# A change to a kernel

A Trainium2 kernel in raw Bass. Each change is traced through the code before it is run; then its result is given, and at the end why.

## The inputs

From the reference program:

~~~python
D_MODEL = 1024
BATCH = 1
SEQ = 512
DEPTH = 1
CHUNK = 64
CONV_CH = D_MODEL
CONV_WIDTH = 31
SG_WIDTH = D_MODEL
SG_HEADS = 8
SG_HEAD_DIM = SG_WIDTH // SG_HEADS
SG_BLOCK = 128
N_GROUPS = 4
EXPERTS_PER_GROUP = 8
N_EXPERTS = N_GROUPS * EXPERTS_PER_GROUP
TOP_K = 2
D_EXPERT = D_MODEL // 2
EXPERT_BLOCK = 256
IN_COLS = 2 * CONV_CH + 2 * SG_WIDTH + 2 * D_MODEL
EPS = 1e-6
N_HEADS_A = 8
HEAD_DIM_A = 64
N_IDX_HEADS = 16
IDX_DIM = 64
TOPK_MAX = 256
N_HEADS_B = 8
QK_NOPE_DIM = 64
QK_ROPE_DIM = 32
V_DIM_B = 64
Q_LORA = 384
KV_LORA = 256
D_MIX = N_HEADS_A * HEAD_DIM_A + N_HEADS_B * V_DIM_B
D_FF = 2816
ROPE_THETA = 10000.0
Q_BLOCK = 128
PROJ_SIZES = (
    N_HEADS_A * HEAD_DIM_A,
    HEAD_DIM_A,
    HEAD_DIM_A,
    N_IDX_HEADS * IDX_DIM,
    IDX_DIM,
    N_IDX_HEADS,
    Q_LORA,
    KV_LORA,
    QK_ROPE_DIM,
)
D_PROJ = sum(PROJ_SIZES)
_drawn_inputs = setup_inputs
def setup_inputs(seed=0):
    out = dict(first_inputs(seed))
    for name, value in second_inputs(seed + 1).items():
        if name != "x":
            out[name + "_2"] = value
    return out
def setup_inputs(seed=0):
    import zlib
    import numpy as np
    out = dict(_drawn_inputs(seed))
    spreads = {}
    factors = {'conv_ln_g': 2.897,
     'sg_ln_g': 3.708,
     'sg_ln_b': 3.307,
     'b_sg': 4.55,
     'b_router_group': 3.818,
     'b_router_expert': 4.312,
     'g_q_lat_2': 5.801,
     'g_kv_lat_2': 3.269,
     'g_ffn2_2': 3.158}
    for name, (base, spread) in spreads.items():
        noise = np.random.default_rng([zlib.crc32(name.encode()), seed]).standard_normal(out[name].shape)
        drawn = base * np.exp(spread * noise) if base else spread * noise
        out[name] = __import__('jax').numpy.asarray(drawn.astype(out[name].dtype))
    for name, factor in factors.items():
        out[name] = (out[name] * factor).astype(out[name].dtype)
    return out
~~~

## The kernel

This version passes the check below. Parts that the changes do not touch are left out, as marked.

~~~python
from contextlib import ExitStack
import numpy as np
import concourse.bass as bass
from concourse import mybir
P = 128
T = 512
TT = T // P
D = 1024
KT = D // P
EPS = 1e-6
CONV_W = 31
PAD = CONV_W - 1
HEADS_SG = 8
DVE_CONV = 6
N_OWN = D // P - DVE_CONV
SG_CHUNK = 64
GROUPS, PER_GROUP = 4, 8
EXPERTS = GROUPS * PER_GROUP
D_EXP = 512
TOP = 2
CAP, CAP_BITS = 64, 6
PASSES = (TOP * T) // CAP + EXPERTS
FF = 2816
FT = FF // P
HALF = D // 2
HALF_T = T // 2
BIG = 1.0e5
NEG = -1.0e30
FAR = -3.0e38
MARK = -3.3e38
AWAY = 99.0
HA, HDA, HI, HB = 8, 64, 16, 8
NOPE, ROPE, VB = 64, 32, 64
QL, KVL = 384, 256
C_QA, C_KA, C_VA, C_QI = 0, 512, 576, 640
C_KI, C_WI, C_CQ, C_CKV, C_KR = 1664, 1728, 1744, 2128, 2384
NARROW = 384
TOPK = 128
RAW, SPLIT = 4, 2
WSLOTS = 3
CK, CN = 2, 512
F32 = mybir.dt.float32
F32R = mybir.dt.float32r
I32 = mybir.dt.int32
ALU = mybir.AluOpType
ACT = mybir.ActivationFunctionType
AX = mybir.AxisListType
C_IN, G_IN, N_IN = 0, 0, 12
C_SGO, G_SGO = 48, 12
C_CVO, G_CVO = 56, 14
C_WO, G_WO = 64, 16
C_UP = [72, 186]
G_UP = [18, 38]
N_UP = 11
C_DN = [116, 230]
G_DN = [29, 49]
C_MIX, G_MIX, N_MIX = 158, 31, 5
C_MO, G_MO = 178, 36
PRODUCTS = ("A11B11", "S3T3", "A12B21", "S2T2", "A22T4", "S1T1", "S4B22")
QUARTERS = {0: (0, 0), 2: (1, 0), 6: (1, 1)}
# ... lines 61 to 67 stand in the diff
K_CB = 640
K_IOTA = 1152
K_TOK = 1216
K_HALF = 1220
K_CA = 1224
K_SA, K_CBT, K_SB = K_CA + T, K_CA + 2 * T, K_CA + 3 * T
K_N = K_CA + 4 * T
K_Q = K_N
K_I2 = K_Q + P + 2 * T
K_ALL = K_I2 + T
def constants():
    c = np.zeros((P, K_ALL), np.float32)
    p = np.arange(P)
    c[:, K_ID:K_ID + P] = np.eye(P)
    c[:, K_ONE:K_ONE + P] = 1
    c[:, K_UP:K_UP + P] = p[:, None] < p[None, :]
    def rotation(starts, half):
        m = np.zeros((P, P), np.float32)
        for s in starts:
            for j in range(half):
                m[s + half + j, s + j] = -1
                m[s + j, s + half + j] = 1
        return m
    c[:, K_RA:K_RA + P] = rotation((0, HDA), HDA // 2)
    c[:, K_RB:K_RB + P] = rotation((NOPE,), ROPE // 2)
    c[:, K_CB + 384:K_CB + 512] = np.where(p[None, :] <= p[:, None], 0, NEG)
    c[:, K_IOTA:K_IOTA + 64] = np.arange(64)
    c[:, K_TOK:K_TOK + TT] = p[:, None] + P * np.arange(TT)
    c[:, K_HALF] = p // CAP
    def angles(dim):
        inv = np.float32(10000.0) ** (-np.arange(0, dim, 2, dtype=np.float32) / np.float32(dim))
        return np.arange(T, dtype=np.float32)[None, :] * inv.astype(np.float32)[:, None]
    a = angles(HDA)[p % (HDA // 2)]
    c[:, K_CA:K_CA + T], c[:, K_SA:K_SA + T] = np.cos(a), np.sin(a)
    b = angles(ROPE)[p % (ROPE // 2)]
    rope = ((p >= NOPE) & (p < NOPE + ROPE))[:, None]
    c[:, K_CBT:K_CBT + T] = np.where(rope, np.cos(b), 1)
    c[:, K_SB:K_SB + T] = np.where(rope, np.sin(b), 0)
    c[:, K_Q:K_Q + P] = rotation(range(0, P, ROPE), ROPE // 2)
    c[:, K_Q + P:K_Q + P + T], c[:, K_Q + P + T:K_I2] = np.cos(b), np.sin(b)
    c[:, K_I2:K_ALL] = 2 * np.arange(T)
    return c
def program(nc, A, out):
    with ExitStack() as ctx:
        def sb(name, n, dt=F32):
            return ctx.enter_context(nc.sbuf_tensor(name, [P, n], dt))
        def sem(name):
            return ctx.enter_context(nc.semaphore(name))
        NR = GROUPS + EXPERTS
        const = sb("const", K_N)
        vec = sb("vec", 432)
        wr_ = sb("w_router", KT * NR + NR)
        scatter_row = sb("scatter_row", PASSES + 4, I32)
        sched = sb("schedule", 2 * PASSES + 3 + EXPERTS, I32)
        e_int = sb("expert_of_pass", 2 * PASSES, I32)
        mix_gain = sb("mix_gain", 8)
        g_cur = [sb(f"gather_now{b}", 1, I32) for b in range(2)]
        s_cur = [sb(f"scatter_now{b}", 1, I32) for b in range(2)]
        pos_i = sb("slot_of_token", TT * TOP, I32)
        row_gain = sb("gathered_row_gain", 8)
        gather_row = sb("gather_row", PASSES + 4, I32)
        eps_t = sb("eps", 3)
        sb("up_to_a_boundary", 5)
        xT_ = sb("xT", KT * T)
        raw_ = sb("w_raw", RAW * CK * CN)
        with nc.sbuf_tensor("expert_down_third", [P, 2 * SPLIT * CK * CN], F32) as wd3_:
            pass
        whi_ = sb("w_hi", SPLIT * CK * CN, F32R)
        wlo_ = sb("w_lo", SPLIT * CK * CN, F32R)
        stat_mean = sb("stat_mean", T)
        stat_std = sb("stat_std", T)
        eps_col = eps_t[:, 0:1]
        sq_ = sb("sq", 2 * T)
        junk = sb("unused_squares", T)
        def tiles(t, n=T):
            return t[:, :].rearrange("p (k n) -> p k n", n=n)
        xT, sq = tiles(xT_), tiles(sq_)
        raw = raw_[:, :].rearrange("p (s k n) -> p s k n", s=RAW, k=CK)
        whi = whi_[:, :].rearrange("p (s k n) -> p s k n", s=SPLIT, k=CK)
        wlo = wlo_[:, :].rearrange("p (s k n) -> p s k n", s=SPLIT, k=CK)
# ... lines 148 to 172 left out
        with ExitStack() as c1:
# ... lines 174 to 178 left out
            with ExitStack() as c2:
# ... lines 180 to 182 left out
                dx_ = c2.enter_context(nc.sbuf_tensor("down_operands", [P, DSLOTS * 4 * HALF_T], F32R))
# ... lines 184 to 202 left out
        dxh, dxl = (dx_[:, :].rearrange("p (s f k n) -> p s f k n", s=DSLOTS, f=2, k=CK)[:, :, f] for f in range(2))
# ... lines 204 to 251 left out
        w_lo = sem("w_lo_ready")
        w_used = sem("w_used")
# ... lines 254 to 301 left out
        def square(eng, src, gain=1.0):
            if cnt["sq_act"] >= 2:
                eng.wait_ge(sq_u, cnt["sq_act"] - 1)
            eng.activation(sq[:, cnt["sq_act"] % 2, :], src, ACT.Square, scale=gain).then_inc(sq_r, 1)
            cnt["sq_act"] += 1
        def squares(eng, src, tile_wait, n=KT, gain=None):
            for k in range(n):
                tile_wait(k)
                square(eng, src[:, k, :], 1.0 if gain is None else gain[:, k:k + 1])
# ... lines 311 to 328 left out
        def rows_ready(eng, stage, half, t):
            if stage % 2 and half and t != 1:
                eng.wait_ge(x1_r, rows_before(stage, 1) + (1 if t else 2))
            elif stage % 2 or t == TT - 1:
# ... lines 333 to 335 left out
        def turn_half(eng, bt, half, ready=None, ts=range(TT)):
            for t in ts:
                if ready is not None:
# ... lines 339 to 352 left out
        def square_row(eng, out, src, total):
            eng.wait_ge(rsq_r, cnt["rsq"])
            eng.activation(out, src, ACT.Square, accum_out=total).then_inc(rsq_r, 1)
# ... lines 356 to 395 left out
        def load_chunk(eng, c, slot, src, second=None, n2=0):
            if not isinstance(c, int) or c >= RAW:
                eng.wait_ge(w_lo, c - RAW + 1)
            if second is None:
                eng.dma_start(raw[:, slot, :, :], src).then_inc(w_raw[slot], 16)
            else:
                eng.dma_start(raw[:, slot, :, 0:CN // 2], src).then_inc(w_raw[slot], 16)
                eng.dma_start(raw[:, slot, :, CN // 2:CN], second).then_inc(w_raw2[slot], 16)
        def split_hi(eng, c0, k, i=0, step=0, up=None, n=CN):
            slot = (c0 + k) % RAW
            eng.wait_ge(w_raw[slot], 16 * ((c0 + k) // RAW + 1) + i * (16 * step // RAW))
            if up is not None:
                eng.wait_ge(w_raw2[slot], 16 * (up // RAW + 1) + i * (16 * step // RAW))
            if step or c0 + k >= SPLIT:
                eng.wait_ge(w_used, c0 + k - SPLIT + 1 + i * step)
            eng.activation(whi[:, (c0 + k) % SPLIT, :, 0:n], raw[:, slot, :, 0:n], ACT.Copy).then_inc(w_hi, 1)
        def split_lo(eng, c0, k, i=0, step=0, n=CN):
            slot, s = (c0 + k) % RAW, (c0 + k) % SPLIT
            eng.wait_ge(w_hi, c0 + k + 1 + i * step)
            eng.tensor_tensor(wlo[:, s, :, 0:n], raw[:, slot, :, 0:n], whi[:, s, :, 0:n].bitcast(F32),
                              ALU.subtract).then_inc(w_lo, 1)
# ... lines 417 to 420 left out
        def mul_chunk(eng, c0, k, g, kts, xh, xl, first, last, i=0, step=0, ms=range(4)):
            s = (c0 + k) % SPLIT
            eng.wait_ge(w_lo, c0 + k + 1 + i * step)
# ... lines 424 to 428 left out
            mm.then_inc(w_used, 1)
        def mul_group(eng, c0, g, xh, xl, i=0, step=0):
            if step or g >= 2:
                eng.wait_ge(evac[g % 2], seen(g) - 1 + i * (step // 8))
            for k in range(4):
                mul_chunk(eng, c0, k, g, (2 * k, 2 * k + 1), xh, xl, k == 0, k == 3, i, step)
# ... lines 435 to 456 left out
        def stat(o, t=None):
            return small[:, o:o + TT] if t is None else small[:, o + t:o + t + 1]
        def row(name, n):
            src = A[name]
            src = src.rearrange("o h q -> o (h q)") if len(src.shape) == 3 else src
            return src.to_broadcast([P, n])
        def x1_ready(eng, half, t):
            rows_ready(eng, 0, half, t)
        def sp_vectors(sp):
            for name, (o, n) in at.items():
                src = A[name]
                src = src.rearrange("(k p) -> k p", p=P) if len(src.shape) == 1 else \
                    src.rearrange("o (k p) -> (o k) p", p=P)
                sp.dma_start(vec_rows[o % P:o % P + n, o // P, :], src).then_inc(vec_in, 16)
# ... lines 471 to 530 left out
        def mul_rows(eng, c, g, kts, xh, xl, first, last):
            s = c % SPLIT
            eng.wait_ge(w_lo, c + 1)
# ... lines 534 to 542 left out
            mm.then_inc(w_used, 1)
        def pe_block1(pe):
# ... lines 545 to 577 left out
            def turn_rows(src, t):
                b = (4, 6, 0, 2)[t]
                for k in range(KT):
                    mm = pe.transpose(psum[:, b + k // 4, (k % 4) * P:(k % 4 + 1) * P], src[:, k, t * P:(t + 1) * P], ident)
# ... lines 582 to 611 left out
            def first_chunk():
                s = C_IN % SPLIT
                pe.wait_ge(w_lo, C_IN + 1)
# ... lines 615 to 619 left out
                mm.then_inc(w_used, 1)
# ... lines 621 to 691 left out
        def act_block1(act):
            def read_group(g):
                act.wait_ge(w_used, C_IN + 4 * g + 4)
# ... lines 695 to 721 left out
            def square_rows(src, i, mean, sum_):
# ... lines 723 to 725 left out
                act.activation(row_squares, src[:, t, :], ACT.Square, bias=stat(mean, t), accum_out=stat(sum_, t)).then_inc(
# ... lines 727 to 823 left out
        def dve_block1(dve):
# ... lines 825 to 845 left out
            def read_glu(g):
                dve.wait_ge(w_used, C_IN + 4 * g + 4)
# ... lines 848 to 853 left out
            done = [0]
            def convolve(n):
                for i in range(done[0], min(done[0] + n, KT * (CONV_W - 1))):
# ... lines 857 to 866 left out
                done[0] += n
# ... lines 868 to 895 left out
            def read_gated(g, name, gate_):
                dve.wait_ge(w_used, 4 * g + 4)
# ... lines 898 to 972 left out
        def residual_rows(dve, stage, half, used, scale=None, ts=range(TT)):
            g = ROWS_G[stage] + half
            for t in ts:
                if t < TT - 1:
                    dve.wait_ge(row_done, (TT - 1) * (stage + half) + stage // 2 + t + 1)
                else:
                    dve.wait_ge(w_used, used)
                rows = rows_tok[:, t, half * HALF:half * HALF + HALF]
                if scale is None:
# ... lines 982 to 986 left out
        moe = {n: sem("moe_" + n) for n in (
            "h_tok", "h_dram", "routed", "table",
            "tables", "x_t", "x", "gu", "act", "prod", "h_t", "h", "y", "pass", "done", "begun", "sums", "drained", "pair", "prepared", "hot", "spread", "gu_half")}
# ... lines 990 to 1036 left out
        def expert_rows(name, e, k):
            src = A[name].rearrange("o e (h p k) n -> (o e) p h k n", p=P, k=k)
            return src[e] if isinstance(e, int) else src[bass.ds(e, 1)].rearrange("o p h k n -> p (o h) k n")
        def load_gate_up(sp, e, b, hs=(0, 1)):
            for h in hs:
                landed = (w_gu, w_gu2)[h]
                for w, name in enumerate(("w_expert_gate", "w_expert_up")):
                    src = A[name].rearrange("o e (h p k) n -> (o e) h p k n", p=P, k=KT // 2)
                    src = src[e, h] if isinstance(e, int) else src[bass.ds(e, 1), h].rearrange("o p k n -> p (o k) n")
                    sp.dma_start(wgu[b][:, w, h * KT // 2:(h + 1) * KT // 2, :], src).then_inc(landed[b], 16)
# ... lines 1047 to 1057 left out
        def sp_moe(sp):
            sp.wait_ge(w_used, C_WO)
# ... lines 1060 to 1064 left out
            sp.wait_ge(w_used, C_WO + 8)
# ... lines 1066 to 1074 left out
            def end_of(i, b):
                o = S_END + WSLOTS * i + b
                place = sched[0:1, o:o + 1] if isinstance(i, int) else sched[0:1, bass.ds(o, 1)]
# ... lines 1078 to 1095 left out
            sp.wait_ge(moe["done"], 1)
# ... lines 1097 to 1103 left out
        def logits_part(pe, k):
            if k < 4:
                pe.wait_ge(xt_a, k + 1)
            elif k % 2 == 0:
# ... lines 1108 to 1116 left out
        def pe_moe(pe):
# ... lines 1118 to 1141 left out
            def turn(n, b):
                pe.wait_ge(gathered[b], 16 * (n // 2 + 1) if isinstance(n, int) else n * 8 + (16 - 8 * b))
                if not isinstance(n, int) or n >= 2:
# ... lines 1145 to 1148 left out
            def gate_up(n, b, w, halfway, turns):
                for k in range(KT):
                    if k == KT // 2:
                        if halfway is not None:
# ... lines 1153 to 1161 left out
            def down(n, b, w):
# ... lines 1163 to 1168 left out
            def turns_of(n):
                return pe.value_load(sched[0:1, n:n + 1] if isinstance(n, int) else sched[0:1, bass.ds(S_TURN + n, 1)],
                                     min_val=0, max_val=EXPERTS // WSLOTS)
            def slot_of(n):
                return pe.value_load(sched[0:1, S_SLOT + n:S_SLOT + n + 1] if isinstance(n, int)
# ... lines 1174 to 1193 left out
            def second_half(n, b):
                turns, slot = turns_of(n), slot_of(n)
                def down_of(w):
                    pe.wait_ge(w_dn[w], turns * 16 + 16)
                    down(n, b, w)
                pe.wait_ge(moe["h"], n + 1)
                if not isinstance(n, int) or n >= 2:
# ... lines 1201 to 1214 left out
            pe.sem_inc(moe["pass"], 1)
# ... lines 1216 to 1250 left out
        def act_moe(act):
# ... lines 1252 to 1267 left out
            def pass2(n, b):
                act.wait_ge(moe["gu"], n + 2)
                if not isinstance(n, int) or n >= 2:
# ... lines 1271 to 1293 left out
        def dve_moe(dve):
            dve.wait_ge(tables_in, 48)
            dve.tensor_tensor(both_gains, gain_of("norm_final_g"), gain_of("g_ffn1_2"), ALU.mult).then_inc(gain_r, 1)
            dve.wait_ge(w_lo, C_WO + 8)
# ... lines 1298 to 1416 left out
            def weighted(n, b):
                dve.wait_ge(moe["pass"], n + 2)
                if not isinstance(n, int) or n >= 2:
                    dve.wait_ge(scattered[b], (n - b) * 8)
                w = row_weight[:, n:n + 1] if isinstance(n, int) else row_weight[:, bass.ds(n, 1)]
# ... lines 1422 to 1437 left out
            n = last_pair(dve)
            h_in(n, 0)
            product(n + 1, 1)
            dve.sem_inc(moe["drained"], 1)
            for t in range(TT):
                sum_rows(dve, t)
        def sum_rows(dve, t):
            dve.wait_ge(y_in[t], 16)
            dve.tensor_tensor(rows_tok[:, t, :], y_tok[:, t, 0, :], rows_tok[:, t, :], ALU.add).then_inc(moe["pair"], 1)
            dve.wait_ge(moe["pair"], 2 * t + 1)
            dve.tensor_tensor(rows_tok[:, t, :], y_tok[:, t, 1, :], rows_tok[:, t, :], ALU.add).then_inc(moe["pair"], 1)
        def sum_last(dve, t):
            dve.wait_ge(moe["spread"], t + 1)
            dve.wait_ge(moe["pair"], 2 * t + 2)
            b = (4 + 2 * t) % 8
            if t < TT - 1:
                dve.tensor_tensor(rows_tok[:, t, :], psum[:, b:b + 2, :].rearrange("p b n -> p (b n)"), rows_tok[:, t, :],
                                  ALU.add).then_inc(moe["sums"], 1)
                return
            for q in range(2):
                cols = slice(q * T, q * T + T)
                dve.tensor_tensor(rows_tok[:, t, cols], psum[:, b + q, :], rows_tok[:, t, cols], ALU.add).then_inc(
                    moe["sums"], 1)
        def pool_moe(pool):
            pool.wait_ge(lg_u, KT)
            pool.memset(ar1[:, 24576:25600], 0.0).then_inc(idx_r, 1)
            pool.wait_ge(moe["tables"], 1)
            pool.wait_ge(moe["h_dram"], 16 * TT)
            def gather(n, b):
                if not isinstance(n, int) or n >= 2:
                    pool.wait_ge(moe["x_t"], n - 1)
                if isinstance(n, int) and n < 2:
                    now = gather_row[:, n:n + 1]
                    pool.sem_inc(idx_r, 1)
                else:
                    g = gather_row[:, n:n + 1] if isinstance(n, int) else gather_row[:, bass.ds(n, 1)]
                    now = g_cur[b][:, 0:1]
                    pool.tensor_copy(g_cur[b][:, :], g).then_inc(idx_r, 1)
                    pool.wait_ge(idx_r, 4 if isinstance(n, int) and n == 2 else 2 * n - 1)
                pool.sem_inc(moe["begun"], 1)
                pool.indirect_dma_start(xg[b], None, h_dram[:, :], bass.IndirectOffsetOnAxis(ap=now, axis=0),
                                        bounds_check=2 * T - 1, oob_is_err=False).then_inc(gathered[b], 16)
            def scatter(n, b):
                s = scatter_row[:, n:n + 1] if isinstance(n, int) else scatter_row[:, bass.ds(n, 1)]
                if not isinstance(n, int) or n >= 2:
                    pool.wait_ge(scattered[b], (n - b) * 8)
                pool.tensor_copy(s_cur[b][:, :], s).then_inc(idx_r, 1)
                pool.wait_ge(idx_r, 2 * n + 6)
                pool.wait_ge(moe["y"], n + 1)
                pool.sem_inc(moe["begun"], 1)
                pool.indirect_dma_start(y_dram[:, :], bass.IndirectOffsetOnAxis(ap=s_cur[b][:, 0:1], axis=0), y_row[b], None,
                                        bounds_check=2 * TOP * T - 1, oob_is_err=False).then_inc(scattered[b], 16)
            pool.wait_ge(moe["prepared"], 64)
            pool.wait_ge(idx_r, 1)
            gather(0, 0)
            gather(1, 1)
            gather(2, 0)
            pool.wait_ge(moe["tables"], 2)
            def two(i):
                for b in range(2):
                    gather(2 * i + 3 + b, 1 - b)
                    scatter(2 * i + b, b)
            two(0)
            total = pool.value_load(sched[0:1, S_END + EXPERTS - 1:S_END + EXPERTS], min_val=EXPERTS, max_val=PASSES)
            with pool.Fori(1, PASSES // 2) as i:
                with pool.If(i * 2 + 2 < total):
                    two(i)
            n = last_pair(pool)
            for b in range(2):
                pool.wait_ge(scattered[b], n * 8)
                pool.wait_ge(gathered[b], n * 8 + (32 - 16 * b))
            pool.sem_inc(moe["done"], 1)
            pool.wait_ge(moe["prepared"], 80)
            for b in range(2):
                pool.tensor_copy(token_col[:, b:b + 1], gather_row[:, bass.ds(n + b, 1)]).then_inc(idx_r, 1)
                pool.wait_ge(idx_r, 2 * n + 5 + 2 * b)
                pool.sem_inc(moe["begun"], 1)
                pool.tensor_scalar(hot_of[b], junk[:, :], const[:, K_HALF:K_HALF + 1], token_col[:, b:b + 1], ALU.add,
                                   ALU.is_equal).then_inc(idx_r, 1)
            pool.wait_ge(idx_r, 2 * n + 8)
# ... lines 1518 to 1524 stand in the diff
        dx_lo = sem("down_operand_lo_ready")
        first_kept = sem("down_first_product_kept")
        joined = sem("down_sums_joined")
        fscaled_r = sem("ffn_gate_scaled")
        fprod_r = sem("ffn_products_scaled")
        diag = ar3[:, 24576:25088]
        kept = sq_[:, :].rearrange("p (t n) -> p t n", t=2)
        row_junk = ar3[:, 8192:9216]
        over_root = stat_std[:, :].unsqueeze(1).to_broadcast([P, 2, T])
        def pair_size(m):
            return min(CK, N_UP - CK * m)
        def down_weights(j):
            return A[f"w{j + 1}_down_2"].rearrange("o (k e p) n -> p e (o k) n", e=2, p=P)
        def weight_quarter(down, m, e, half):
            return down[:, e, CK * m:CK * m + pair_size(m), half * CN:half * CN + CN]
        def term(j, n, m):
            return terms[j][n][:, CK * m:CK * m + pair_size(m), :]
        def weights_of(down, j, prod, m):
            if prod in QUARTERS:
                return weight_quarter(down, m, *QUARTERS[prod])
            return term(j, TERM_OF[prod], m)
        def raw_of_down(j, x):
            return raw[:, (C_DN[j] + x) % RAW, 0:pair_size(x % N_CH), :]
        def operand_of(x):
            prod, m = x // N_CH, x % N_CH
            ks, first, second = slice(CK * m, CK * m + pair_size(m)), slice(0, HALF_T), slice(HALF_T, T)
            return (act[:, ks, 0, first], act[:, ks, 0, second], act[:, ks, 1, first], s2[:, ks, :],
                    act[:, ks, 1, second], s1[:, ks, :], s4[:, ks, :])[prod]
        def down_slots(x):
            s, n = x % DSLOTS, pair_size(x % N_CH)
            third = hlo_[:, 4 * T:8 * T].rearrange("p (f k n) -> p f k n", f=2, k=CK)
            high, low = (whi[:, s], wlo[:, s]) if s < SPLIT else (third[:, 0], third[:, 1])
            return high[:, 0:n, :], low[:, 0:n, :], dxh[:, s, 0:n, :], dxl[:, s, 0:n, :]
        def sp_ffn(sp, j):
            gate = A[f"w{j + 1}_gate_2"].rearrange("o (k p) n -> p (o k) n", p=P)
            up = A[f"w{j + 1}_up_2"].rearrange("o (k p) n -> p (o k) n", p=P)
            down = A[f"w{j + 1}_down_2"].rearrange("o (k p) n -> p (o k) n", p=P)
            H = CN // 2
            def load_group(g, i=0, ks=range(4)):
                c = (g + 2 * i) * H
                cols = slice(c, c + H) if isinstance(c, int) else bass.ds(c, H)
                for k in ks:
                    load_chunk(sp, C_UP[j] + 4 * g + k + 8 * i, (C_UP[j] + k) % RAW, gate[:, 2 * k:2 * k + 2, cols],
                               up[:, 2 * k:2 * k + 2, cols])
            if j == 0:
                sp.wait_ge(moe["drained"], 1)
                load_group(0, ks=(0,))
                sp.wait_ge(moe["spread"], 1)
                load_group(0, ks=(1,))
                sp.wait_ge(moe["spread"], TT)
                load_group(0, ks=(2, 3))
                load_group(1)
            with sp.Fori(1 - j, N_UP // 2) as i:
                for g in range(2):
# ... lines 1579 to 1585 stand in the diff
                sp.dma_start(raw[:, (C_DN[j] + x) % RAW, 0:pair_size(m), :], weights_of(down, j, prod, m)).then_inc(
                    w_raw[(C_DN[j] + x) % RAW], 16)
            if j:
                sp.wait_ge(joined, 16)
# ... lines 1590 to 1614 stand in the diff
                k = g + 2 * i
                k = slice(k, k + 1) if isinstance(k, int) else bass.ds(k, 1)
                n = N_SUM_OPS * j + 4 * g + 8 * i
                a11, a12 = act[:, k, 0, 0:HALF_T], act[:, k, 1, 0:HALF_T]
                a21, a22 = act[:, k, 0, HALF_T:T], act[:, k, 1, HALF_T:T]
                pool.tensor_tensor(a21, a11, a21, ALU.subtract).then_inc(sums_r, 1)
                pool.wait_ge(sums_r, n + 1)
                pool.tensor_tensor(s2[:, k, :], a22, a21, ALU.add).then_inc(sums_r, 1)
                pool.wait_ge(sums_r, n + 2)
                pool.tensor_tensor(s4[:, k, :], s2[:, k, :], a12, ALU.subtract).then_inc(sums_r, 1)
                pool.tensor_tensor(s1[:, k, :], s2[:, k, :], a11, ALU.subtract).then_inc(sums_r, 1)
            token_sums(0)
            token_sums(1)
# ... lines 1628 to 1633 stand in the diff
                turn_half(pe, 4, 0, lambda t: pe.wait_ge(moe["sums"], max(t + 1, 2)))
                hold_clock(pe, 0, 2)
                def second_halves(t):
                    pe.wait_ge(lo_r, 4 * KT + 4)
                    pe.wait_ge(moe["sums"], TT + 1)
                first_group(pe, C_UP[j], G_UP[j], 4, second_halves, 3)
            else:
                first_group(pe, C_UP[j], G_UP[j], 6, lambda t: group_read(pe, G_MO + 1), 2)
            mul_groups(pe, C_UP[j] + 4, G_UP[j] + 1, N_UP - 1, hhi, hlo)
            banks = (4, 6, 0, 2, 4, 0, 2)
            group_read(pe, G_DN[j] - 2)
            for x in range(N_DN):
                prod, m = x // N_CH, x % N_CH
                if m == 0:
                    if prod == 2:
                        group_read(pe, G_DN[j] - 1)
                    if prod == 4:
                        pe.wait_ge(first_kept, j + 1)
                        pe.wait_ge(joined, 8 * j + 1)
                    if prod == 5:
                        pe.wait_ge(joined, 8 * j + 4)
                    if prod == 6:
                        pe.wait_ge(joined, 8 * j + 5)
                pe.wait_ge(w_lo, C_DN[j] + x + 1)
                pe.wait_ge(dx_lo, N_DN * j + x + 1)
                w_h, w_l, x_h, x_l = down_slots(x)
                n = pair_size(m)
                order = [(a, t) for t in range(2) for a in range(n)] if m == N_CH - 1 else \
                    [(a, t) for a in range(n) for t in range(2)]
                for a, t in order:
                    f, o = slice(t * P, t * P + P), psum[:, banks[prod] + t, :]
                    begin, end = m == 0 and a == 0, m == N_CH - 1 and a == n - 1
                    pe.matmul(o, x_h[:, a, f], w_h[:, a, :], start=begin, stop=False)
                    pe.matmul(o, x_l[:, a, f], w_h[:, a, :], start=False, stop=False)
                    mm = pe.matmul(o, x_h[:, a, f], w_l[:, a, :], start=False, stop=end)
                    if x == N_DN - 1 and t == 0:
                        mm.then_inc(row_done, 1)
                mm.then_inc(w_used, 1)
                if j == 0 and x == 6 * N_CH + 2:
                    group_read(pe, G_DN[0])
                    turn_half(pe, 4, 0)
        def act_ffn(act, j):
            def gate(g, i=0):
                act.wait_ge(fscaled_r, N_UP * j + g + 1 + 2 * i)
                act.activation(gated[:, g % 2, :, :], gated[:, g % 2, :, :], ACT.Silu).then_inc(fgate_r, 1)
            def group(g, i=0, step=0, ks=range(4)):
                for k in ks:
                    if k == 3 and g:
                        gate(g - 1, i)
                    split_hi(act, C_UP[j] + 4 * g, k, i, step, up=16 + 4 * N_UP * j + 4 * g + k)
            group(0, ks=(0,))
            if j == 0:
                for t in range(TT):
                    if t == TT - 1:
                        act.wait_ge(gain_r, 2)
                        turned_high(act, 4, 4, both_gains, range(4))
                    act.wait_ge(moe["sums"], t + 1 if t < TT - 1 else TT + 1)
                    square_row(act, row_junk, rows_tok[:, t, :], stat(X_SQ, t))
                group(0, ks=(1,))
                act.wait_ge(rsq_r, cnt["rsq"])
                act.activation(stat(X_INV), stat(X_SQ), ACT.Sqrt, bias=eps_col, scale=1.0 / D).then_inc(rroot_r, 1)
                group(0, ks=(2,))
                turned_high(act, 4, 4, both_gains, range(4, KT))
                for t in range(TT):
                    if t == 2:
                        group(0, ks=(3,))
                    act.wait_ge(x3_r, t + 1)
                    square_row(act, row_junk, rows_tok[:, t, :], stat(V_SQ, t))
                act.wait_ge(rsq_r, cnt["rsq"])
                act.activation(stat(V_INV), stat(V_SQ), ACT.Sqrt, bias=eps_col, scale=1.0 / D).then_inc(rroot_r, 1)
            else:
                square_half(act, 2, 1, range(TT - 1))
                group(0, ks=(1,))
                square_half(act, 2, 1, (TT - 1,))
                root_of_halves(act, 5)
                group(0, ks=(2,))
                turned_high(act, 6, 4, gain_of("g_ffn2_2"), range(4, KT))
                group(0, ks=(3,))
            group(1, ks=(0, 1))
            group(1, ks=(2, 3))
# ... lines 1714 to 1717 left out
            for x in range(N_DN):
                prod, m = x // N_CH, x % N_CH
                w_h, _, x_h, _ = down_slots(x)
                r = C_DN[j] + x
                act.wait_ge(w_raw[r % RAW], 16 * (r // RAW + 1))
                act.wait_ge(w_used, C_DN[j] + (x - 1 if x < SPLIT else x - 2 if x >= DSLOTS else 0))
# ... lines 1724 to 1731 left out
                if x == N_CH + 2:
                    act.wait_ge(w_used, C_DN[j] + N_CH)
# ... lines 1734 to 1736 left out
                if j == 0 and x == 6 * N_CH + 4:
                    act.wait_ge(w_lo, C_DN[0] + 6 * N_CH)
                    turned_high(act, 5, 4, gain_of("g_mix_2"), range(4))
        def dve_ffn(dve, j):
            def scaled(g, i=0):
                dve.wait_ge(w_used, C_UP[j] + 4 * g + 4 + 8 * i)
                b = 4 * ((G_UP[j] + g) % 2)
                dve.tensor_tensor(gated[:, g % 2, :, :], psum[:, b:b + 2, :], over_root, ALU.mult).then_inc(fscaled_r, 1)
            def products(g, i=0):
# ... lines 1746 to 1750 left out
                kt = slice(kt, kt + 2) if isinstance(kt, int) else bass.ds(kt, 2)
                dve.tensor_tensor(act_tiles[:, kt, :], gated[:, g % 2, :, :], psum[:, b:b + 2, :],
                                  ALU.mult).then_inc(evac[g % 2], 1)
            def group(g, i=0, step=0):
                for k in range(4):
                    if k == 1 and g == 1 and isinstance(i, int):
                        spread_read(dve, 1 + 2 * j, 4)
                    split_lo(dve, C_UP[j] + 4 * g, k, i, step)
# ... lines 1759 to 1796 left out
            def add_bank(used, b, rows, scale=0.5):
                dve.wait_ge(w_used, C_DN[j] + used)
# ... lines 1799 to 1803 left out
            def after(x):
# ... lines 1805 to 1817 left out
                if x == 4 * N_CH + 2:
                    dve.wait_ge(w_used, C_DN[j] + 4 * N_CH)
# ... lines 1820 to 1840 left out
            def last_rows():
                for t in range(2):
                    if t == 0:
                        dve.wait_ge(row_done, 2 * (TT - 1) * (j + 1) + j + 1)
                    else:
                        dve.wait_ge(w_used, C_DN[j] + N_DN)
# ... lines 1847 to 1849 left out
            for x in range(N_DN):
# ... lines 1851 to 1853 left out
                dve.wait_ge(w_hi, C_DN[j] + x + 1)
                dve.tensor_tensor(w_l, raw_of_down(j, x), w_h.bitcast(F32), ALU.subtract).then_inc(w_lo, 1)
# ... lines 1856 to 1933 left out
        def sp_mix(sp):
            wv = A["w_in_2"].rearrange("o (k p) n -> p (o k) n", p=P)
            def cols(k, dst, src, n, s):
                slot = (C_MIX + k) % RAW
                sp.dma_start(raw[:, slot, :, dst:dst + n], wv[:, 2 * (k % 4):2 * (k % 4) + 2, src:src + n]).then_inc(s, 16)
            with nc.allow_non_contiguous_dma(reason="narrow columns"):
                for k in range(4):
                    sp.wait_ge(w_lo, C_MIX + k - RAW + 1)
                    cols(k, 0, C_KA, 64, w_raw[(C_MIX + k) % RAW])
                    for dst, src, n in ((64, C_KI, 64), (128, C_VA, 64), (192, C_KR, ROPE), (224, C_WI, 2 * HI),
                                        (256, C_CKV, P)):
                        cols(k, dst, src, n, kv_cols[k % 4])
# ... lines 1946 to 1948 left out
            for k in range(12, 16):
                sp.wait_ge(w_lo, C_MIX + k - RAW + 1)
                cols(k, 0, C_CKV + P, P, w_raw[(C_MIX + k) % RAW])
                cols(k, P, C_CQ, QL, kv_cols[k % 4])
            sp.wait_ge(w_used, C_MIX)
# ... lines 1954 to 1967 left out
            for g in range(2):
                for k in range(4):
                    load_chunk(sp, C_MO + 4 * g + k, (C_MO + k) % RAW,
                               wo[:, 2 * MO_K[k]:2 * MO_K[k] + 2, CN * g:CN * g + CN])
                    if g == 1 and k == 1:
                        sp.wait_ge(w_used, C_MIX + 20)
# ... lines 1974 to 2027 left out
        def pe_mix(pe):
            first_group(pe, C_MIX, G_MIX, 5, lambda t: group_read(pe, G_DN[0] + 1), 2, range(3))
            def rotate_rows(rs):
                group_read(pe, G_MIX + rot_group[rs[0]])
                for r in rs:
                    src, kind = ropes[r]
                    pe.matmul(psum[:, rot_bank[r], :], rot_of[kind], src, start=True, stop=True).then_inc(mx["rot"], 1)
# ... lines 2035 to 2119 left out
            for u in range(len(units) + 6):
# ... lines 2121 to 2124 left out
                elif u < len(units) and u % 2 == 0:
# ... lines 2126 to 2238 left out
        def dve_mix(dve):
            dsts = [ar3[:, 2560:4096], ar3[:, 18688:20736], ar3[:, 20736:22784], ar3[:, 4096:6144], ar3[:, 0:2048]]
            def read_group(g):
                dve.wait_ge(w_used, C_MIX + 4 * g + 4)
# ... lines 2243 to 2261 left out
            def rotated(r):
                src = ropes[r][0]
                dve.wait_ge(mx["rot_read"], r + 1)
                dve.wait_ge(mx["cos"], r + 1)
                if r:
                    dve.tensor_tensor(src, cos_at(r), pr[:, r % 3, :], ALU.add).then_inc(mx["rope"], 1)
# ... lines 2268 to 2313 left out
            done = 0
            def choose_to(n):
                nonlocal done
                while done < n:
                    choose(done)
                    done += 1
# ... lines 2320 to 2415 left out
        def pool_mix(pool):
            pool.wait_ge(tables_in, 48)
            pool.wait_ge(w_used, C_MIX)
# ... lines 2419 to 2551 left out
~~~

## The check

Each version is built for the chip and then run in the instruction-level simulator with its race detector on. The run must end, and the outputs must be finite and agree with the reference within bounds. A version can fail by a data race, a semaphore race, a deadlock, NaN or inf, wrong values, a read of memory that it has not written, or a refusal by the build. The simulator fills memory that was never written with NaN and refuses most reads of bytes that still belong to an earlier tile.

## Change 1, to the kernel above

~~~diff
--- before.py
+++ after.py
@@ -61,7 +61,9 @@
 TERM_OF = {1: 0, 3: 1, 4: 2, 5: 3}
 N_CH = (N_UP + 1) // 2
 N_DN = len(PRODUCTS) * N_CH
-DSLOTS, TERMS = 3, 16 * 8 * N_CH
+DSLOTS, TERMS = 3, 16 * 4 * N_CH
+TERM_STEPS = ((0, (0, 1)), (1, (0, 0)), (2, (1, 0)), (3, (0, 1)), (0, (1, 1)), (3, (0, 0)), (1, 0), (2, 1))
+TERMS_FROM = 16
 ROWS_G = (G_WO, G_DN[0], G_MO, G_DN[1])
 TURNED = (19, 32, 39)
 K_ID, K_ONE, K_UP, K_RA, K_RB = 0, 128, 256, 384, 512
@@ -1518,7 +1520,7 @@
             pool.sem_inc(moe["hot"], 2)
         fgate_r = sem("ffn_gate_ready")
         sums_r = sem("token_sums_ready")
-        terms_r = [sem(f"weight_terms_ready{j}") for j in range(2)]
+        terms_r = [sem(f"weight_terms_ready{n}") for n in range(2)]
         terms = [[nc.dram_tensor(f"weight_terms{j}{n}", (P, N_UP, CN), F32, kind="Internal").ap() for n in range(4)]
                  for j in range(2)]
         dx_hi = sem("down_operand_hi_ready")
@@ -1579,7 +1581,8 @@
                     load_group(g, i)
             load_group(N_UP - 1)
             down = down_weights(j)
-            sp.wait_ge(terms_r[j], TERMS)
+            for done in terms_r:
+                sp.wait_ge(done, TERMS * (j + 1))
             for x in range(N_DN):
                 prod, m = x // N_CH, x % N_CH
                 sp.wait_ge(w_lo, C_DN[j] + x - RAW + 1)
@@ -1590,25 +1593,19 @@
                 sp.dma_start(sq_[:, :], A["g_final_2"].rearrange("(o d) -> o d", o=1).to_broadcast([P, D])).then_inc(
                     tables_in, 16)
         N_SUM_OPS = 4 * N_UP
+        def term_step(pool, j, n):
+            step, m = n // N_CH, n % N_CH
+            down = down_weights(j)
+            to, source = TERM_STEPS[step]
+            src = weight_quarter(down, m, *source) if isinstance(source, tuple) else term(j, source, m)
+            done = terms_r[n % 2]
+            pool.wait_ge(done, TERMS * j + 16 * (n // 2))
+            pool.dma_start(term(j, to, m), src, accum_op=ALU.add if step >= 4 else ALU.bypass).then_inc(done, 16)
         def pool_terms(pool, j):
-            down = down_weights(j)
-            def term_dma(n, src, step=None):
-                for m in range(N_CH):
-                    pool.dma_start(term(j, n, m), src(m), accum_op=ALU.bypass if step is None else ALU.add).then_inc(
-                        terms_r[j], 16)
-            def quarter(e, half):
-                return lambda m: weight_quarter(down, m, e, half)
-            term_dma(0, quarter(0, 1))
-            term_dma(1, quarter(0, 0))
-            term_dma(2, quarter(1, 0))
-            term_dma(3, quarter(0, 1))
-            pool.wait_ge(terms_r[j], 4 * N_CH * 16)
-            term_dma(0, quarter(1, 1), 1)
-            term_dma(3, quarter(0, 0), 1)
-            pool.wait_ge(terms_r[j], 6 * N_CH * 16)
-            term_dma(1, lambda m: term(j, 0, m), 1)
-            pool.wait_ge(terms_r[j], 7 * N_CH * 16)
-            term_dma(2, lambda m: term(j, 1, m), 1)
+            if j == 0:
+                pool.wait_ge(w_used, TERMS_FROM)
+            for n in range(8 * N_CH):
+                term_step(pool, j, n)
         def pool_ffn(pool, j):
             def token_sums(g, i=0):
                 pool.wait_ge(evac[g % 2], seen(G_UP[j] + g) + i)
@@ -1628,6 +1625,7 @@
             with pool.Fori(1, (N_UP - 1) // 2) as i:
                 for g in range(2):
                     token_sums(g, i)
+            pool.wait_ge(w_lo, C_DN[j] + N_CH)
             token_sums(N_UP - 1)
         def pe_ffn(pe, j):
             if j == 0:
~~~

### Trace

1. The diff, hunk by hunk.
 - Constants: `TERMS` goes from 16 * 8 * N_CH to 16 * 4 * N_CH. `TERM_STEPS` and `TERMS_FROM = 16` are new.
 - `terms_r`: still two semaphores, and the loop variable is now n.
 - `sp_ffn`: one wait on `terms_r[j]` becomes waits on both at `TERMS * (j + 1)`.
 - `pool_terms`: the four unaccumulated passes, the four accumulating passes and three waits become 48 calls of `term_step`, each with its own wait. For j = 0 a `w_used` wait of 16 comes first.
 - `pool_ffn`: `pool.wait_ge(w_lo, C_DN[j] + N_CH)` now stands before `token_sums(N_UP - 1)`.

2. Counts. N_UP = 11, N_CH = 6, N_DN = 42 and TERMS = 384. A call of `pool_terms` runs n = 0..47, with 24 DMAs on each parity, so each semaphore gains 24 * 16 = 384. For j = 0 both end at 384 and for j = 1 at 768. SP waits for 384 and then 768 on both. The old maximum on one semaphore was also 768, so the counter range does not grow.

3. Can a wait be met by the wrong increments? For j = 0, n = 0 waits `terms_r[0]` >= 0, n = 1 waits `terms_r[1]` >= 0, and n = 2 waits `terms_r[0]` >= 16. In the middle, n = 25 waits `terms_r[1]` >= 192, which is all twelve earlier odd DMAs. The last, n = 47, waits >= 368, which is 23 earlier DMAs. Each wait equals the sum of all earlier increments on that semaphore, so only one DMA per semaphore is in flight. The Trainium skill's DMA page warns that two DMAs in flight on one semaphore can fill each other's counts. Here that cannot occur. For j = 1, n = 0 and n = 1 wait for 384 on their own semaphore, so no later increment can stand in for a missing one in SP's wait of 384.

4. Accumulation order. The waits between passes are gone, so does each read-modify-write follow the write it depends on?
 - Step 4, n = 24 + m, adds to term 0, written by n = m. The distance is 24, even, so the parity is the same and the wait covers it.
 - Step 5, n = 30 + m, adds to term 3, written by n = 18 + m. The distance is 12.
 - Step 6, n = 36 + m, reads term 0, last written by n = 24 + m, and adds to term 1, written by n = 6 + m. The distances are 12 and 30.
 - Step 7, n = 42 + m, reads term 1, last written by n = 36 + m, and adds to term 2, written by n = 12 + m. The distances are 6 and 30.
 Since N_CH = 6 is even, every dependency stays within one parity. An odd N_CH would have broken this, but N_CH = (11 + 1) // 2 is 6.

5. The other semaphore's DMA may overlap: n and n - 1. Inside a step they touch m and m - 1, that is rows [2m, 2m + 2) and [2m - 2, 2m) of one term, which are disjoint. At the boundaries, n = 24 (term 0, m 0) overlaps n = 23 (term 3, m 5). n = 36 (reads term 0 m 0, adds term 1 m 0) overlaps n = 35 (term 3 m 5). n = 42 (reads term 1 m 0, adds term 2 m 0) overlaps n = 41 (reads term 0 m 5, adds term 1 m 5). No byte is shared. The skill's warning about an accumulating DMA beside another access of the same bytes is met by the waits.

6. Sources against the old code. Steps 0 to 3 copy (0,1), (0,0), (1,0), (0,1) into terms 0, 1, 2, 3, as before. Step 4 adds (1,1) to term 0, step 5 adds (0,0) to term 3, step 6 adds term 0 to term 1, and step 7 adds term 1 to term 2. These match the removed lines. The last m = 5 has `pair_size` 1 on both sides. `accum_op` is `ALU.add` from step 4 on and `ALU.bypass` before. Accumulation is allowed on DMAs issued from GpSimd, which is where these are. Values do not change.

7. The SP side. The weights of products 1, 3, 4 and 5 are read from DRAM terms. Both waits cover all 48 DMAs of that j, including the odd ones, so no read precedes its last write.

8. `pool.wait_ge(w_used, 16)`. PE increments `w_used` once per chunk, and the input product has 48 chunks, so 16 arrives after its fourth group. Could PE need a Pool result before that? The printed waits of `mul_chunk` and `mul_group` are on `w_lo` and `evac`; the printed readers of those groups are ACT and DVE. The call site and Pool's first-block work are left out. No printed line makes those chunks depend on Pool work behind this wait.

9. `pool.wait_ge(w_lo, C_DN[j] + 6)`: is there a cycle? Reaching it needs the low splits of down chunks x = 0..5.
 - SP loads x after `w_lo` >= C_DN + x - 3 and after the terms.
 - ACT waits at x = 0, 1 for `w_used` C_DN - 1 and C_DN, at x = 2 for C_DN, and at x = 3, 4, 5 for C_DN + 1, + 2, + 3.
 - PE reaches C_DN + 3 by multiplying chunks 0..2, all of product 0.
 - Product 0 takes `act[:, ks, 0, first]`, which is a11. `token_sums` only reads a11 and writes a21.
 So the six splits need no sum of group 10. That group is first needed in product 1 at m = 5, x = 11, past the point awaited. For j = 0 the value is 122 and for j = 1 it is 236.

10. Does that wait close a cycle through the terms? SP's down loads need 384 * (j + 1), so `pool_terms(j)` must stand ahead of the end of `pool_ffn(j)` on Pool's queue. The call sites are left out. The new `w_used` threshold of 16 fits a call in the first block for j = 0, but the place for j = 1 is not shown. No printed line puts it behind.

11. Later sums. Group 10's four operations are only delayed. Their internal waits use n = 44j + 40 and its successors, unchanged, and the increments stay in Pool order. ACT's consumer waits are among left-out lines. The delay removes no ordering edge.

12. Weighing. The riskiest new access is the accumulate of step 7 onto term 2 reading term 1, six DMAs after its last write. It is closed by `pool.wait_ge(done, TERMS * j + 16 * (n // 2))` with N_CH even. The riskiest new wait is the one on `w_lo`, and product 0's independence from the sums closes it as far as the printed lines go. What remains open is a deadlock through unprinted call sites. The forecast is a pass.

Verdict before the run: it passes the check (chance of passing: 82 in 100).

### Result

The version passed the check. It also gave the right result on a Trainium2 chip.

## Why change 1 passed

A near version failed with a semaphore race:

~~~text
SemaphoreRace: Pool (I-1040) waits for semaphore $200 weight_terms_ready0 >= 16, which can be met by Pool (I-1037) (incremented it to 16) and also by Pool (I-1038) (incremented it to 32): on hardware the wait may pass after either.
~~~

From that version to this one:

~~~diff
--- before.py
+++ after.py
@@ -62,7 +62,7 @@
 N_CH = (N_UP + 1) // 2
 N_DN = len(PRODUCTS) * N_CH
-DSLOTS, TERMS = 3, 16 * 8 * N_CH
+DSLOTS, TERMS = 3, 16 * 4 * N_CH
 TERM_STEPS = ((0, (0, 1)), (1, (0, 0)), (2, (1, 0)), (3, (0, 1)), (0, (1, 1)), (3, (0, 0)), (1, 0), (2, 1))
-TERMS_AHEAD, TERMS_FROM = 2, 16
+TERMS_FROM = 16
 ROWS_G = (G_WO, G_DN[0], G_MO, G_DN[1])
 TURNED = (19, 32, 39)
@@ -1521,5 +1521,5 @@
         fgate_r = sem("ffn_gate_ready")
         sums_r = sem("token_sums_ready")
-        terms_r = [sem(f"weight_terms_ready{j}") for j in range(2)]
+        terms_r = [sem(f"weight_terms_ready{n}") for n in range(2)]
         terms = [[nc.dram_tensor(f"weight_terms{j}{n}", (P, N_UP, CN), F32, kind="Internal").ap() for n in range(4)]
                  for j in range(2)]
@@ -1582,5 +1582,6 @@
             load_group(N_UP - 1)
             down = down_weights(j)
-            sp.wait_ge(terms_r[j], TERMS)
+            for done in terms_r:
+                sp.wait_ge(done, TERMS * (j + 1))
             for x in range(N_DN):
                 prod, m = x // N_CH, x % N_CH
@@ -1598,9 +1599,7 @@
             to, source = TERM_STEPS[step]
             src = weight_quarter(down, m, *source) if isinstance(source, tuple) else term(j, source, m)
-            if n in (4 * N_CH, 6 * N_CH, 7 * N_CH):
-                pool.wait_ge(terms_r[j], 16 * n)
-            elif n >= TERMS_AHEAD:
-                pool.wait_ge(terms_r[j], 16 * (n - TERMS_AHEAD + 1))
-            pool.dma_start(term(j, to, m), src, accum_op=ALU.add if step >= 4 else ALU.bypass).then_inc(terms_r[j], 16)
+            done = terms_r[n % 2]
+            pool.wait_ge(done, TERMS * j + 16 * (n // 2))
+            pool.dma_start(term(j, to, m), src, accum_op=ALU.add if step >= 4 else ALU.bypass).then_inc(done, 16)
         def pool_terms(pool, j):
             if j == 0:
~~~

The break could most easily come from keeping two accumulating-chain DMAs in flight and waiting for the older one. In the near version both increment the same `terms_r[j]`. There n = 2 waits for `16 * (2 - 2 + 1)` = 16 after n = 0 and n = 1 have been issued. The message says that this 16 can be met by I-1037 or by I-1038; these are likely n = 0 and n = 1.

The passing version selects `done = terms_r[n % 2]` and waits for `TERMS * j + 16 * (n // 2)`, which is every earlier increment of that semaphore. One DMA per semaphore is then in flight, so no count is ambiguous. SP waits for 384, then 768, on both.

The rule comes from the message. The Trainium skill's DMA page agrees: two DMAs in flight on one semaphore can fill each other's count.

Data order holds too. When n is issued, its own wait covers n - 2, and the wait before n - 1 covered n - 3. The shortest dependency is 6 DMAs, and adjacent DMAs touch different rows or different terms. The earlier kernel was protected by waits for the full count issued so far, such as `4 * N_CH * 16`.

The near run says nothing of the added `w_lo` wait. Product 0 needs only a11, so it can advance while group 10's sums are delayed.

The trace in hindsight. The forecast was right. Step 3 decided it: each wait equals all earlier increments on its semaphore.

Step 4 is false in "An odd N_CH would have broken this". The wait before n - 1 had already covered the other parity up to n - 3, so everything up to n - 2 is complete whatever the parity. With N_CH = 5 the shortest dependency, 5, would still be ordered. Step 12 repeats the error as "closed by" the wait "with N_CH even"; evenness is not needed.

Steps 8, 10 and 11 rested partly on left-out lines. The pass settles the doubts about deadlock through the unprinted call sites and about the left-out consumers of the delayed sums.

To carry over. When DMAs are kept in flight behind partial-count waits, check that each wait equals all increments issued so far on its semaphore, or that each one it leaves out is ordered after the increments it counts. With two alternating semaphores, count the coverage of both through the issuing queue's earlier waits before judging data dependencies.
